# A change to a kernel

A Trainium2 kernel in Tile. Each change is traced through the code before it is run; then its result is given, and at the end why.

## The inputs

From the reference program:

~~~python
D_MODEL = 2048
BATCH = 1
SEQ = 512
DEPTH = 1
RMS_EPS = 1e-6
PLE_DIM = 256
SSD_HEAD_DIM = 64
SSD_INNER = D_MODEL
SSD_HEADS = SSD_INNER // SSD_HEAD_DIM
SSD_GROUPS = 4
SSD_STATE = 128
SSD_BC = SSD_GROUPS * SSD_STATE
SSD_CHUNK = 256
CONV_K = 4
CONV_CH = SSD_INNER + 2 * SSD_BC
POOL_WINDOWS = (2, 4, 8, 16)
POOL_WIDTH = D_MODEL
POOL_GROUPS = len(POOL_WINDOWS)
POOL_GROUP_W = POOL_WIDTH // POOL_GROUPS
ATTN_PATTERNS = ((128, 1), (512, 4), (2048, 16))
ATTN_HEAD_DIM = 128
ATTN_HEADS_PER_GROUP = 4
ATTN_HEADS = ATTN_HEADS_PER_GROUP * len(ATTN_PATTERNS)
ATTN_QKV_W = ATTN_HEADS * ATTN_HEAD_DIM
ATTN_OUT = ATTN_HEADS_PER_GROUP * ATTN_HEAD_DIM
ATTN_BLOCK = 128
N_BRANCHES = 3
IN_SIZES = (SSD_INNER, CONV_CH, SSD_HEADS,
            POOL_WIDTH, POOL_WIDTH,
            ATTN_QKV_W, ATTN_QKV_W, ATTN_QKV_W,
            ATTN_OUT,
            N_BRANCHES * D_MODEL)
N_IN = sum(IN_SIZES)
IN_SPLITS = tuple(int(s) for s in np.cumsum(IN_SIZES)[:-1])
~~~

The reference program's inputs, by name, type and shape:

~~~text
x: float32 [1, 512, 2048]
p: float32 [1, 1, 512, 256]
norm_g: float32 [1, 2048]
w_in: float32 [1, 2048, 20512]
conv_w: float32 [1, 4, 3072]
conv_b: float32 [1, 3072]
dt_bias: float32 [1, 32]
a_log: float32 [1, 32]
d_skip: float32 [1, 32]
ssd_norm_g: float32 [1, 2048]
w_br_ssd: float32 [1, 2048, 2048]
pool_w: float32 [1, 4, 512, 512]
pool_scale: float32 [1, 2048]
w_br_pool: float32 [1, 2048, 2048]
q_norm_g: float32 [1, 128]
k_norm_g: float32 [1, 128]
w_br_attn: float32 [1, 512, 2048]
w_out: float32 [1, 2048, 2048]
ple_norm_g: float32 [1, 2048]
w_ple_gate: float32 [1, 2048, 2048]
w_ple_proj: float32 [1, 256, 2048]
~~~

## The kernel

This version passes the check below.

~~~python
from collections import deque
from contextlib import ExitStack
import concourse.bass as bass
import concourse.tile as tile
from concourse import mybir
from concourse.masks import make_identity
from concourse._compat import with_exitstack
F32 = mybir.dt.float32
F32R = mybir.dt.float32r
AF = mybir.ActivationFunctionType
ALU = mybir.AluOpType
AX = mybir.AxisListType
PSUM = bass.MemoryType.PSUM
DRAM = bass.MemoryType.DRAM
L = 512
D = 2048
NT = 54
EPS = 1e-6
NEG = -3e38
SCALE = 128.0 ** -0.5
Z_SSD, XBC, BM, CM, DT = 0, 2048, 4096, 4608, 5120
U_POOL, Z_POOL, QO, KO, VO, Z_ATT, GATES = 5152, 7200, 9248, 10784, 12320, 13856, 14368
WINDOWS = (2, 4, 8, 16)
DIL = (1, 4, 4)
@with_exitstack
def hybrid_kernel(ctx: ExitStack, tc: tile.TileContext, x, p, norm_g, w_in, conv_w, conv_b, dt_bias, a_log,
                  d_skip, ssd_norm_g, w_br_ssd, pool_w, pool_scale, w_br_pool, q_norm_g, k_norm_g, w_br_attn,
                  w_out, ple_norm_g, w_ple_gate, w_ple_proj, out):
    nc = tc.nc
    V, A, G, PE = nc.vector, nc.scalar, nc.gpsimd, nc.tensor
    x, out = x[0], out[0]
    p, w_in, conv_w = p[0, 0], w_in[0], conv_w[0]
    w_br_ssd, pool_w, w_br_pool, w_br_attn = w_br_ssd[0], pool_w[0], w_br_pool[0], w_br_attn[0]
    w_out, w_ple_gate, w_ple_proj = w_out[0], w_ple_gate[0], w_ple_proj[0]
    const = ctx.enter_context(tc.tile_pool(name="const", bufs=1))
    big = ctx.enter_context(tc.tile_pool(name="big", bufs=2))
    tp = ctx.enter_context(tc.tile_pool(name="tp", bufs=NT))
    wp = ctx.enter_context(tc.tile_pool(name="wp", bufs=3))
    psum = ctx.enter_context(tc.tile_pool(name="psum", bufs=3, space=PSUM))
    dram = ctx.enter_context(tc.tile_pool(name="dram", bufs=1, space=DRAM))
    ctx.enter_context(tc.manual_schedule())
    def T(name="t", dtype=F32):
        return tp.tile([128, L], dtype, name=name, tag="t")
    def PS():
        return psum.tile([128, L], F32, name="ps", tag="s", bufs=3)
    def PG():
        return psum.tile([128, L], F32, name="pg", tag="g", bufs=5)
    def rows(t):
        return slice(t * 128, (t + 1) * 128)
    tasks, other = deque(), deque()
    now = {"t": 0}
    def step(q):
        while q:
            try:
                next(q[0])
                return
            except StopIteration:
                q.popleft()
    def tick():
        now["t"] += 1
        step(tasks)
        step(other)
    def flush():
        while tasks or other:
            tick()
    def fresh(t0, n):
        while now["t"] < t0 + n:
            yield
    plan, raws, parts = [], {}, {}
    state = {"dma": 0, "split": 0}
    EARLY = 6
    def load(n):
        while state["dma"] <= n and state["dma"] < len(plan):
            src, k, c = plan[state["dma"]]
            t = wp.tile([128, k, c], F32, name="raw", tag="raw", bufs=2)
            nc.sync.dma_start(out=t, in_=src.rearrange("(k p) c -> p k c", p=128))
            raws[state["dma"]] = t
            state["dma"] += 1
    def split(n):
        while state["split"] <= n and state["split"] < len(plan):
            i = state["split"]
            load(i)
            r = raws.pop(i)
            _, k, c = plan[i]
            if c == 32:
                hl = wp.tile([128, k, 2 * c], F32R, name="hi", tag="hi")
                A.copy(hl[:, :, 0:c], r)
                V.tensor_sub(hl[:, :, c:], r, hl[:, :, 0:c].bitcast(F32))
                parts[i] = hl
            else:
                hi = wp.tile([128, k, c], F32R, name="hi", tag="hi")
                lo = wp.tile([128, k, c], F32R, name="lo", tag="lo")
                A.copy(hi, r)
                (G if 1 < i < EARLY else V).tensor_tensor(lo, r, hi.bitcast(F32), op=ALU.subtract)
                parts[i] = (hi, lo)
            state["split"] += 1
            load(i + 2)
    jobs = []
    def product(ps, lh, ll, rh, rl, first, last):
        PE.matmul(ps, lhsT=lh, rhs=rh, start=first, stop=False)
        PE.matmul(ps, lhsT=lh, rhs=rl, start=False, stop=False)
        PE.matmul(ps, lhsT=ll, rhs=rh, start=False, stop=last)
    def job_a(w, c0, kn, xk, evac, pre=None, post=None):
        es = []
        for e in range(kn // 2):
            plan.append((w[e * 256:(e + 1) * 256, c0:c0 + L], 2, L))
            es.append(len(plan) - 1)
        def run():
            ps = {}
            for e, idx in enumerate(es):
                split(idx + (1 if idx < 4 else 2))
                hi, lo = parts.pop(idx)
                for t in range(4):
                    if e == 0:
                        ps[t] = PG()
                    for k in range(2):
                        kt = 2 * e + k
                        xh, xl = xk(kt, t)
                        product(ps[t], xh, xl, hi[:, k], lo[:, k], kt == 0, kt == kn - 1)
                if e == len(es) - 1:
                    for t in range(4):
                        evac(t, ps[t])
                    if post:
                        post()
                tick()
        jobs.append((pre, run))
    def job_b(w, c0, kn, xk, evac, pre=None, post=None, tiles=2):
        es = []
        for e in range(kn // 4):
            plan.append((w[e * 512:(e + 1) * 512, c0:c0 + tiles * 128], 4, tiles * 128))
            es.append(len(plan) - 1)
        def run():
            ps = {}
            for e, idx in enumerate(es):
                split(idx + 2)
                hi, lo = parts.pop(idx)
                for n in range(tiles):
                    if e == 0:
                        ps[n] = PG()
                    for k in range(4):
                        kt = 4 * e + k
                        xh, xl = xk(kt)
                        product(ps[n], hi[:, k, rows(n)], lo[:, k, rows(n)], xh, xl, kt == 0, kt == kn - 1)
                if e == len(es) - 1:
                    for n in range(tiles):
                        evac(n, ps[n])
                    if post:
                        post()
                tick()
        jobs.append((pre, run))
    def hook(f):
        jobs.append((f, lambda: None))
    ident = const.tile([128, 128], F32, name="ident")
    make_identity(nc, ident)
    cols = const.tile([128, 188], F32, name="cols")
    SG, PSC, PLG, CB, QK, CW, DSK = 0, 16, 32, 48, 72, 76, 172
    small = const.tile([128, 160], F32, name="small")
    small_at = {"n": 0}
    def sm(n):
        a = small_at["n"]
        small_at["n"] += n
        assert small_at["n"] <= 160
        return small[:, a:a + n]
    ss16, rt16 = sm(16), sm(16)
    ss16b, rt16b = sm(16), sm(16)
    scr16, scr16b = sm(16), sm(16)
    def rsqrt(dst, src, tmp, inv_n):
        V.tensor_scalar(src, src, inv_n, EPS, op0=ALU.mult, op1=ALU.add)
        A.activation(tmp, src, AF.Sqrt)
        V.reciprocal(dst, tmp)
        V.tensor_mul(tmp, dst, dst)
        V.tensor_mul(tmp, tmp, src)
        V.tensor_scalar(tmp, tmp, -0.5, 1.5, op0=ALU.mult, op1=ALU.add)
        V.tensor_mul(dst, dst, tmp)
    def split_to(hi, lo, src):
        A.copy(hi, src)
        V.tensor_sub(lo, src, hi.bitcast(F32))
    def split_scaled(hi, lo, ps, col):
        A.activation(hi, ps, AF.Identity, scale=col)
        V.scalar_tensor_tensor(lo, ps, col, hi.bitcast(F32), op0=ALU.mult, op1=ALU.subtract)
    def row_bcast(ap1, n, off=0):
        return bass.AP(tensor=ap1.tensor, offset=ap1.offset + off, ap=[[0, 128], [1, n]])
    ple_d = dram.tile([L, D], F32, name="ple_d")
    pT = {}
    def load_p():
        pt = []
        for i in range(2):
            t = T("p")
            nc.sync.dma_start(out=t.rearrange("q (t c) -> q t c", t=2),
                              in_=p[i * 256:(i + 1) * 256, :].rearrange("(t q) c -> q t c", q=128))
            pt.append(t)
        return pt
    xt = [[T("x") for _ in range(4)] for _ in range(4)]
    def load_xt(t):
        for j in range(4):
            nc.sync.dma_start(out=xt[t][j], in_=x[rows(t), j * L:(j + 1) * L])
    def load_columns():
        va, vb = T("va"), T("vb")
        V.memset(va[0:80, 0:128], 0.0)
        for o, ap, n in ((SG, ssd_norm_g, 16), (PSC, pool_scale, 16), (PLG, ple_norm_g, 16), (CB, conv_b, 24),
                         (QK, q_norm_g, 1), (QK + 1, k_norm_g, 1)):
            G.dma_start(out=va[o:o + n, 0:128], in_=ap[0].rearrange("(r c) -> r c", c=128))
        G.dma_start(out=vb[0:96, 0:128], in_=conv_w.rearrange("k (r c) -> (k r) c", c=128))
        for i in range(2):
            G.dma_start(out=cols[64 * i:64 * i + 64, DSK:DSK + 16],
                        in_=bass.AP(tensor=d_skip.tensor, offset=d_skip.offset + i, ap=[[0, 64], [2, 16]]))
        yield
        yield
        ps = PS()
        PE.transpose(ps[:, 0:76], va[0:76, 0:128], ident[0:76, 0:76])
        PE.transpose(ps[:, 128:224], vb[0:96, 0:128], ident[0:96, 0:96])
        V.tensor_copy(cols[:, 0:76], ps[:, 0:76])
        V.tensor_copy(cols[:, CW:CW + 96], ps[:, 128:224])
        V.tensor_mul(cols[:, QK + 2:QK + 3], cols[:, QK:QK + 1], cols[:, QK + 1:QK + 2])
    def col(o):
        return cols[:, o:o + 1]
    Hh = big.tile([128, 16, L], F32R, name="hh", tag="H")
    Hl = big.tile([128, 16, L], F32R, name="hl", tag="H")
    HT = [Hh, Hl]
    gb = []
    def warm(n):
        ps = PG()
        for _ in range(n):
            PE.matmul(ps[:, 0:128], lhsT=ident, rhs=ident, start=True, stop=True)
    def start():
        grow = T("grow")
        nc.sync.dma_start(out=grow[0:4], in_=norm_g.rearrange("o (r c) -> (o r) c", c=L))
        pt = load_p()
        load(0)
        load_xt(0)
        load(1)
        load_xt(1)
        load_xt(2)
        A.activation(scr16[:, 0:1], ident[:, 0:1], AF.Sqrt)
        def g_rows(j):
            ps = PG()
            PE.matmul(ps, lhsT=ident[0:4, j:j + 1].to_broadcast([4, 128]), rhs=grow[0:4], start=True, stop=True)
            gb.append(T("gb"))
            A.copy(gb[j], ps)
        warm(4)
        for kt in range(2):
            ps = PS()
            for t in range(4):
                c = (t % 2) * 256 + kt * 128
                PE.transpose(ps[:, rows(t)], pt[t // 2][:, c:c + 128], ident)
            pT[kt] = T("ph", F32R), T("pl", F32R)
            split_to(*pT[kt], ps)
        split(0)
        g_rows(0)
        g_rows(1)
        for j in range(2, 4):
            gb.append(T("gb"))
            G.dma_start(out=gb[j], in_=row_bcast(norm_g, L, j * L))
        load_xt(3)
    def x_sq(t):
        for j in range(4):
            sq = T("sq")
            A.activation(sq, xt[t][j], AF.Square, accum_out=ss16[:, 4 * t + j:4 * t + j + 1])
    def x_scale(t):
        V.tensor_reduce(rt16b[:, t:t + 1], ss16[:, 4 * t:4 * t + 4], axis=AX.X, op=ALU.add)
        rsqrt(rt16[:, t:t + 1], rt16b[:, t:t + 1], scr16[:, t:t + 1], 1.0 / D)
        for j in range(4):
            if j >= 2:
                G.tensor_scalar(xt[t][j], xt[t][j], rt16[:, t:t + 1], 1.0, op0=ALU.mult, op1=ALU.mult)
                G.tensor_tensor(xt[t][j], xt[t][j], gb[j], op=ALU.mult)
            else:
                V.scalar_tensor_tensor(xt[t][j], xt[t][j], rt16[:, t:t + 1], gb[j], op0=ALU.mult, op1=ALU.mult)
    def x_turn(t):
        for j in range(4):
            ps = PS()
            for k in range(4):
                PE.transpose(ps[:, rows(k)], xt[t][j][:, rows(k)], ident)
            pv = ps.rearrange("q (k c) -> q k c", k=4)
            hv, lv = Hh[:, 4 * j:4 * j + 4, rows(t)], Hl[:, 4 * j:4 * j + 4, rows(t)]
            A.copy(hv, pv)
            V.tensor_sub(lv, pv, hv.bitcast(F32))
    def x_norm():
        split(2)
        x_scale(1)
        x_sq(2)
        yield
        x_turn(0)
        split(3)
        x_scale(2)
        x_sq(3)
        yield
        x_turn(1)
        split(4)
        x_scale(3)
        yield
        x_turn(2)
        x_turn(3)
    def hk(kt):
        return HT[0][:, kt], HT[1][:, kt]
    def hkt(kt, t):
        return HT[0][:, kt, rows(t)], HT[1][:, kt, rows(t)]
    def ple_evac(j):
        def f(t, ps):
            o = T("ple")
            if t % 4:
                V.tensor_copy(o, ps)
            else:
                A.copy(o, ps)
            nc.sync.dma_start(out=ple_d[rows(t), j * L:(j + 1) * L], in_=o)
        return f
    hook(start)
    hook(lambda: (x_sq(0), split(1), x_scale(0), x_sq(1)))
    hook(lambda: tasks.append(x_norm()))
    for j in range(4):
        job_a(w_ple_proj, j * L, 2, lambda kt, t: (pT[kt][0][:, rows(t)], pT[kt][1][:, rows(t)]), ple_evac(j))
    hook(flush)
    hook(lambda: tasks.append(load_columns()))
    qT, kT, vv, oo, stat = {}, {}, {}, {}, {}
    masks = {}
    def make_masks():
        m = T("mask")
        masks["t"] = m
        G.memset(m, 0.0)
        G.affine_select(out=m[:, 0:128], in_=m[:, 0:128], compare_op=ALU.is_ge, fill=NEG, base=0,
                        pattern=[[1, 128]], channel_multiplier=-1)
        G.affine_select(out=m[:, 128:256], in_=m[:, 128:256], compare_op=ALU.is_ge, fill=NEG, base=0,
                        pattern=[[-1, 128]], channel_multiplier=1)
        G.affine_select(out=m[:, 256:384], in_=m[:, 256:384], compare_op=ALU.is_ge, fill=NEG, base=0,
                        pattern=[[-1, 128]], channel_multiplier=1)
        v = m[:, 384:388]
        V.tensor_reduce(v, ident.rearrange("q (a c) -> q c a", c=4), axis=AX.X, op=ALU.max)
        V.tensor_scalar(v, v, -NEG, NEG, op0=ALU.mult, op1=ALU.add)
        mv = m[:, 256:384].rearrange("q (a c) -> q a c", c=4)
        V.tensor_tensor(mv, mv, v[:, None, :].to_broadcast([128, 32, 4]), op=ALU.min)
    def qk_evac(raw, ss):
        def f(t, ps):
            q, sq = T("q"), T("sq")
            A.copy(q, ps)
            G.tensor_tensor(sq, q, q, op=ALU.mult)
            V.tensor_reduce(ss[:, 4 * t:4 * t + 4], sq.rearrange("q (h d) -> q h d", h=4), axis=AX.X, op=ALU.add)
            raw[t] = q
        return f
    def qk_norm(gi, raw, ss, rt, tmp, dst, is_k):
        rsqrt(rt, ss, tmp, 1.0 / 128)
        for t in range(4):
            qv = raw[t].rearrange("q (h d) -> q h d", h=4)
            V.tensor_mul(qv, qv, rt[:, 4 * t:4 * t + 4][:, :, None].to_broadcast([128, 4, 128]))
        yield
        yield
        r = DIL[gi]
        for h in range(4):
            ps = PS()
            for t in range(4):
                PE.transpose(ps[:, rows(t)], raw[t][:, rows(h)], ident)
            o = T("kT" if is_k else "qT")
            ov, iv = o, ps
            if r > 1:
                ov = o.rearrange("q (r i) -> q i r", r=r)
                iv = ps.rearrange("q (i r) -> q i r", r=r)
            if is_k:
                A.activation(ov, iv, AF.Identity, scale=col(QK + 2))
            else:
                A.copy(ov, iv)
            dst[gi, h] = o
            if h % 2 == 1:
                yield
    def attn_core(gi, t0):
        yield from fresh(t0, 2)
        nm, den = stat[gi]
        r = DIL[gi]
        for h in range(4):
            oo[gi, h] = T("o")
        for b in range(4):
            wide = gi == 0 and b > 0
            kw = 256 if wide else 128
            nh = L // kw
            k0 = (b - 1) * 128 if wide else b * 128
            if gi == 2:
                mask = masks["t"][:, 256:384]
            elif wide:
                mask = masks["t"][:, 0:256]
            else:
                mask = masks["t"][:, 128:256]
            es = []
            mx = sm_mx[:, 0:4]
            for z in range(4 // nh):
                ps = PS()
                for hh in range(nh):
                    h = z * nh + hh
                    PE.matmul(ps[:, hh * kw:(hh + 1) * kw], lhsT=qT[gi, h][:, rows(b)],
                              rhs=kT[gi, h][:, k0:k0 + kw], start=True, stop=True)
                e = T("e")
                ev = e.rearrange("q (h k) -> q h k", h=nh)
                V.tensor_add(ev, ps.rearrange("q (h k) -> q h k", h=nh),
                             mask[:, None, :].to_broadcast([128, nh, kw]))
                V.tensor_reduce(mx[:, z * nh:(z + 1) * nh], ev, axis=AX.X, op=ALU.max)
                es.append(e)
            V.tensor_scalar(nm[:, 4 * b:4 * b + 4], mx, -SCALE, None, op0=ALU.mult)
            for z in range(4 // nh):
                for hh in range(nh):
                    c = 4 * b + z * nh + hh
                    ev = es[z][:, hh * kw:(hh + 1) * kw]
                    A.activation(ev, ev, AF.Exp, bias=nm[:, c:c + 1], scale=SCALE, accum_out=den[:, c:c + 1])
            yield
            ets = []
            for z in range(4 // nh):
                ps = PS()
                for i in range(4):
                    PE.transpose(ps[:, rows(i)], es[z][:, rows(i)], ident)
                et = T("et")
                if z == 0:
                    A.copy(et, ps)
                else:
                    V.tensor_copy(et, ps)
                ets.append(et)
            yield
            ps = PS()
            for h in range(4):
                z, hh = divmod(h, nh)
                nk = kw // 128
                for kb in range(nk):
                    PE.matmul(ps[:, rows(h)], lhsT=vv[gi, k0 // 128 + kb][:, rows(h)],
                              rhs=ets[z][:, rows(hh * nk + kb)], start=kb == 0, stop=kb == nk - 1)
            for h in range(4):
                if gi == 0:
                    ov, iv = oo[gi, h][:, rows(b)], ps[:, rows(h)]
                else:
                    ov, iv = oo[gi, h].rearrange("q (i r) -> q r i", r=4)[:, b], ps[:, rows(h)]
                if h % 2:
                    V.tensor_copy(ov, iv)
                else:
                    A.copy(ov, iv)
            yield
        if gi == 2:
            other.append(combine())
    sm_mx = sm(4)
    for gi in range(3):
        stat[gi] = (sm(16), sm(16)) if gi == 0 else None
    st_more = const.tile([128, 64], F32, name="st_more")
    stat[1] = (st_more[:, 0:16], st_more[:, 16:32])
    stat[2] = (st_more[:, 32:48], st_more[:, 48:64])
    hook(make_masks)
    def v_perm(gi):
        def f(kt, t):
            if gi == 0:
                return hkt(kt, t)
            return tuple(HT[i][:, kt].rearrange("q (i r) -> q r i", r=4)[:, t] for i in range(2))
        return f
    def v_evac(gi):
        def f(t, ps):
            v = T("v")
            if t % 2:
                V.tensor_copy(v, ps)
            else:
                A.copy(v, ps)
            vv[gi, t] = v
        return f
    def attention(gi):
        rq, rk = {}, {}
        job_a(w_in, QO + gi * L, 16, hkt, qk_evac(rq, ss16),
              post=lambda: tasks.append(qk_norm(gi, rq, ss16, rt16, scr16, qT, False)))
        job_a(w_in, KO + gi * L, 16, hkt, qk_evac(rk, ss16b),
              post=lambda: tasks.append(qk_norm(gi, rk, ss16b, rt16b, scr16b, kT, True)))
        job_a(w_in, VO + gi * L, 16, v_perm(gi), v_evac(gi), post=lambda: tasks.append(attn_core(gi, now["t"])))
    for gi in range(3):
        attention(gi)
    zs_att, Ya = {}, {}
    def za_evac(j):
        def f(n, ps):
            z = T("za")
            A.activation(z, ps, AF.Silu)
            zs_att[2 * j + n] = z
        return f
    w_d = dram.tile([12, L], F32, name="w_d")
    def combine():
        rw = {}
        for gi in range(3):
            r = DIL[gi]
            for s in range(2):
                ps = PS()
                for b in range(4):
                    PE.transpose(ps[0:4, rows(b)], stat[gi][s][:, 4 * b:4 * b + 4], ident)
                o = T("st")
                ov, iv = o[0:4], ps[0:4]
                if r > 1:
                    ov = ov.rearrange("q (i r) -> q r i", r=r)
                    iv = iv.rearrange("q (r i) -> q r i", r=r)
                A.copy(ov, iv)
                rw[gi, s] = o
            yield
        m = T("mn")
        V.tensor_tensor(m[0:4], rw[0, 0][0:4], rw[1, 0][0:4], op=ALU.min)
        V.tensor_tensor(m[0:4], m[0:4], rw[2, 0][0:4], op=ALU.min)
        for gi in range(3):
            V.tensor_sub(rw[gi, 0][0:4], m[0:4], rw[gi, 0][0:4])
            A.activation(rw[gi, 0][0:4], rw[gi, 0][0:4], AF.Exp)
            G.tensor_tensor(rw[gi, 1][0:4], rw[gi, 0][0:4], rw[gi, 1][0:4], op=ALU.mult)
        yield
        z = rw[0, 1]
        V.tensor_add(z[0:4], z[0:4], rw[1, 1][0:4])
        V.tensor_add(z[0:4], z[0:4], rw[2, 1][0:4])
        for i in range(4):
            V.reciprocal(z[0:4, rows(i)], z[0:4, rows(i)])
            yield
        for gi in range(3):
            V.tensor_mul(rw[gi, 0][0:4], rw[gi, 0][0:4], z[0:4])
            G.dma_start(out=w_d[4 * gi:4 * gi + 4, :], in_=rw[gi, 0][0:4])
        yield
        yield
        for h in range(4):
            for gi in range(3):
                wb = T("wb")
                nc.sync.dma_start(out=wb, in_=row_bcast(w_d, L, (4 * gi + h) * L))
                rw[gi, h, "b"] = wb
            yield
            for gi in range(3):
                (V if gi == 0 else G).tensor_tensor(oo[gi, h], oo[gi, h], rw[gi, h, "b"], op=ALU.mult)
            yield
            o = oo[0, h]
            V.tensor_add(o, o, oo[1, h])
            V.tensor_add(o, o, oo[2, h])
            V.tensor_mul(o, o, zs_att[h])
            Ya[h] = o
    for j in range(2):
        job_b(w_in, Z_ATT + j * 256, 16, hk, za_evac(j))
    conv = {}
    def conv_evac(ct0):
        def f(n, ps):
            ct = ct0 + n
            a = T("cv")
            A.activation(a, ps, AF.Identity, bias=col(CB + ct), scale=col(CW + 72 + ct))
            for s in range(1, 4):
                V.scalar_tensor_tensor(a[:, s:], ps[:, :L - s], col(CW + (3 - s) * 24 + ct), a[:, s:],
                                       op0=ALU.mult, op1=ALU.add)
            A.activation(a, a, AF.Silu)
            conv[ct] = a
        return f
    dts = {}
    acT_d = dram.tile([128, 128], F32, name="acT_d")
    eaT_d = dram.tile([128, 128], F32, name="eaT_d")
    def dt_prep():
        d0 = T("dt0")
        dts["bias"], dts["a"] = d0[:, 0:32], d0[:, 32:64]
        dts["d0"] = d0
        for o, ap in ((0, dt_bias), (32, a_log)):
            nc.sync.dma_start(out=d0[:, o:o + 32], in_=row_bcast(ap, 32))
        A.activation(dts["a"], dts["a"], AF.Exp)
        c = T("tri")
        dts["c"] = c
        G.memset(c, 1.0)
        G.affine_select(out=c[:, 0:128], in_=c[:, 0:128], compare_op=ALU.is_ge, fill=0.0, base=0,
                        pattern=[[1, 128]], channel_multiplier=-1)
        dts["tri"], dts["one"] = c[:, 0:128], c[:, 128:256]
    hook(dt_prep)
    def dt_evac(ps):
        o = T("dtf")
        A.copy(o[0:64], ps[0:64])
        other.append(dt_task(o))
    def dt_task(o):
        d1, d2 = T("dt1"), T("dt2")
        d0 = dts["d0"]
        dt, da, acum, ea = (d1[:, rows(i)] for i in range(4))
        dec, etot, t1, t2 = (d2[:, rows(i)] for i in range(4))
        t3, t4 = d0[:, rows(1)], d0[:, rows(2)]
        dts.update(dt=dt, acum=acum, ea=ea, dec=dec, etot=etot)
        yield
        yield
        ps = PS()
        for c in range(4):
            PE.transpose(ps[:, c * 64:c * 64 + 64], o[0:64, rows(c)], ident[0:64, 0:64])
        cv = lambda a: a.rearrange("q (c h) -> q c h", c=4)
        bc = lambda a: a[:, None, :].to_broadcast([128, 4, 32])
        pv = ps[:, 0:256].rearrange("q (c s h) -> q c s h", c=4, s=2)
        V.tensor_tensor(cv(t1), pv[:, :, 0], bc(dts["bias"]), op=ALU.add)
        V.tensor_tensor(cv(t1), pv[:, :, 1], cv(t1), op=ALU.add)
        V.scalar_tensor_tensor(t2, t1, -1.0, t1, op0=ALU.mult, op1=ALU.max)
        A.activation(t2, t2, AF.Exp, scale=-1.0)
        yield
        V.tensor_scalar(t3, t2, 2.0, None, op0=ALU.add)
        V.reciprocal(t4, t3)
        V.tensor_mul(t2, t2, t4)
        V.tensor_mul(t3, t2, t2)
        yield
        V.tensor_scalar(t4, t3, 1.0 / 17, None, op0=ALU.mult)
        for k in (15, 13, 11, 9, 7, 5, 3):
            V.scalar_tensor_tensor(t4, t4, 1.0 / k, t3, op0=ALU.add, op1=ALU.mult)
        yield
        V.scalar_tensor_tensor(t4, t4, 1.0, t2, op0=ALU.add, op1=ALU.mult)
        V.tensor_scalar(t1, t1, 0.0, None, op0=ALU.max)
        V.scalar_tensor_tensor(dt, t4, 2.0, t1, op0=ALU.mult, op1=ALU.add)
        V.scalar_tensor_tensor(cv(da), cv(dt), -1.0, bc(dts["a"]), op0=ALU.mult, op1=ALU.mult)
        yield
        yield
        ps = PS()
        PE.matmul(ps[:, 0:128], lhsT=dts["tri"], rhs=da, start=True, stop=True)
        PE.matmul(ps[:, 128:256], lhsT=dts["one"], rhs=da, start=True, stop=True)
        V.tensor_copy(acum, ps[:, 0:128])
        A.activation(ea, ps[:, 0:128], AF.Exp)
        A.activation(etot, ps[:, 128:256], AF.Exp)
        V.tensor_sub(dec, ps[:, 128:256], acum)
        A.activation(dec, dec, AF.Exp)
        yield
        yield
        ps = PS()
        PE.transpose(ps[:, 0:128], acum, ident)
        PE.transpose(ps[:, 128:256], ea, ident)
        V.tensor_copy(t1, ps[:, 0:128])
        V.tensor_copy(t2, ps[:, 128:256])
        G.dma_start(out=acT_d[:, :], in_=t1)
        G.dma_start(out=eaT_d[:, :], in_=t2)
    btok, cbm = {}, {}
    def ssd_prep(t0):
        yield from fresh(t0, 2)
        for j in range(4):
            bt, ct = conv[16 + j], conv[20 + j]
            ps = PS()
            for c in range(4):
                PE.transpose(ps[:, rows(c)], bt[:, rows(c)], ident)
            btok[j] = T("btok")
            A.copy(btok[j], ps)
            ps = PS()
            for c in range(4):
                PE.matmul(ps[:, rows(c)], lhsT=bt[:, rows(c)], rhs=ct[:, rows(c)], start=True, stop=True)
            cbm[j] = T("cbm")
            V.tensor_mul(cbm[j].rearrange("q (c l) -> q c l", c=4), ps.rearrange("q (c l) -> q c l", c=4),
                         dts["tri"][:, None, :].to_broadcast([128, 4, 128]))
            yield
    bcs, bc_at = {}, {"n": 0}
    def load_bc(n):
        while bc_at["n"] <= min(n, 15):
            j, c = divmod(bc_at["n"], 4)
            b = [T("bc"), T("bc")]
            r = c * 32 + 8 * j
            for i in range(2):
                nc.sync.dma_start(out=b[i], in_=row_bcast(acT_d, L, (r + 4 * i) * 128))
            if c > 0:
                e = T("eb")
                for i in range(2):
                    nc.sync.dma_start(out=e[64 * i:64 * i + 64].rearrange("q (r l) -> q r l", r=4),
                                      in_=bass.AP(tensor=eaT_d.tensor, offset=eaT_d.offset + (r + i) * 128,
                                                  ap=[[0, 64], [256, 4], [1, 128]]))
                b.append(e)
            bcs[bc_at["n"]] = b
            bc_at["n"] += 1
    def ssd_core(j, t0):
        S = None
        hv = lambda a: a.rearrange("q (h d) -> q h d", h=8)
        def hb(name, c):
            return dts[name][:, c * 32 + 8 * j:c * 32 + 8 * j + 8][:, :, None].to_broadcast([128, 8, 64])
        st = {}
        def front(c):
            load_bc(4 * j + c + 2)
            bc = bcs.pop(4 * j + c)
            ps = PS()
            for k in range(4):
                PE.transpose(ps[:, rows(k)], conv[4 * j + k][:, rows(c)], ident)
            xtok, xdt, xdec = T("xtok"), T("xdt"), None
            A.copy(xtok, ps)
            G.tensor_tensor(hv(xdt), hv(xtok), hb("dt", c), op=ALU.mult)
            if c < 3:
                xdec = T("xdec")
                G.tensor_tensor(hv(xdec), hv(xdt), hb("dec", c), op=ALU.mult)
            for i in range(2):
                for h in range(4):
                    n = c * 32 + 8 * j + 4 * i + h
                    V.tensor_scalar(bc[i][:, rows(h)], bc[i][:, rows(h)], dts["acum"][:, n:n + 1], 0.0,
                                    op0=ALU.subtract, op1=ALU.min)
                A.activation(bc[i], bc[i], AF.Exp)
            st[c] = (bc, xdt, xdec)
        load_bc(4 * j)
        yield from fresh(t0, 2)
        front(0)
        yield
        for c in range(4):
            if c < 3:
                front(c + 1)
                yield
            bc, xdt, xdec = st.pop(c)
            for i in range(2):
                bv = bc[i].rearrange("q (h l) -> q h l", h=4)
                V.tensor_mul(bv, bv, cbm[j][:, rows(c)][:, None, :].to_broadcast([128, 4, 128]))
            if c > 0:
                po = PS()
                for k in range(4):
                    PE.matmul(po[:, rows(k)], lhsT=S[:, rows(k)], rhs=conv[20 + j][:, rows(c)],
                              start=True, stop=True)
                y = bc[2]
                V.tensor_mul(y, po, y)
            if c < 3:
                pst = PS()
                PE.matmul(pst, lhsT=btok[j][:, rows(c)], rhs=xdec, start=True, stop=True)
                if c == 0:
                    S = T("S")
                    V.tensor_copy(S, pst)
                else:
                    V.tensor_mul(hv(S), hv(S), hb("etot", c))
                    V.tensor_add(S, S, pst)
            yield
            pd = PS()
            for h in range(8):
                q = slice(64 * (h % 2), 64 * (h % 2) + 64)
                PE.matmul(pd[q, rows(h // 2)], lhsT=xdt[:, h * 64:h * 64 + 64], rhs=bc[h // 4][:, rows(h % 4)],
                          start=True, stop=True)
            if c > 0:
                V.tensor_add(y, y, pd)
            else:
                y = pd
            for k in range(4):
                o = conv[4 * j + k][:, rows(c)]
                V.scalar_tensor_tensor(o, o, col(DSK + 4 * j + k), y[:, rows(k)], op0=ALU.mult, op1=ALU.add)
            ssd_done[j] = c
            yield
    ssd_done = {}
    dt_job_entry = len(plan)
    plan.append((w_in[:, DT:DT + 32], 16, 32))
    def dt_run():
        split(dt_job_entry + 2)
        hl = parts.pop(dt_job_entry)
        ps = PG()
        for kt in range(16):
            xh, xl = hk(kt)
            PE.matmul(ps[0:64], lhsT=hl[:, kt], rhs=xh, start=kt == 0, stop=False)
            PE.matmul(ps[0:64], lhsT=hl[:, kt], rhs=xl, start=False, stop=kt == 15)
        dt_evac(ps)
        tick()
    jobs.append((None, dt_run))
    for ct in range(16, 24, 2):
        job_b(w_in, XBC + ct * 128, 16, hk, conv_evac(ct),
              post=(lambda: tasks.append(ssd_prep(now["t"]))) if ct == 22 else None)
    for j in range(4):
        for i in range(2):
            ct = 4 * j + 2 * i
            job_b(w_in, XBC + ct * 128, 16, hk, conv_evac(ct),
                  post=(lambda j=j: tasks.append(ssd_core(j, now["t"]))) if i else None)
    Y, Yh, Yl, sq_sum = conv, {}, {}, {}
    def z_evac(kt0):
        def f(n, ps):
            kt = kt0 + n
            assert ssd_done[kt // 4] == 3
            z = T("zs")
            A.activation(z, ps, AF.Silu)
            y = Y[kt]
            V.tensor_mul(y, y, z)
            A.activation(z, y, AF.Square)
            if kt == 0:
                sq_sum["t"] = z
            else:
                G.tensor_tensor(sq_sum["t"], sq_sum["t"], z, op=ALU.add)
        return f
    for kt in range(0, 16, 2):
        job_b(w_in, Z_SSD + kt * 128, 16, hk, z_evac(kt))
    def y_norm():
        yield
        s, r, v = sq_sum["t"], T("r"), T("v")
        ps = PS()
        PE.matmul(ps, lhsT=dts["one"], rhs=s, start=True, stop=True)
        V.tensor_scalar(v, ps, 1.0 / D, EPS, op0=ALU.mult, op1=ALU.add)
        A.activation(s, v, AF.Sqrt)
        for i in range(4):
            V.reciprocal(r[:, rows(i)], s[:, rows(i)])
        V.tensor_mul(s, r, r)
        V.tensor_mul(s, s, v)
        V.tensor_scalar(s, s, -0.5, 1.5, op0=ALU.mult, op1=ALU.add)
        V.tensor_mul(r, r, s)
        yield
        for k0 in range(0, 16, 3):
            ks = range(k0, min(k0 + 3, 16))
            for kt in ks:
                V.scalar_tensor_tensor(Y[kt], Y[kt], col(SG + kt), r, op0=ALU.mult, op1=ALU.mult)
            for kt in ks:
                Yh[kt], Yl[kt] = T("yh", F32R), T("yl", F32R)
                A.copy(Yh[kt], Y[kt])
                (V if kt % 3 == 0 else G).tensor_tensor(Yl[kt], Y[kt], Yh[kt].bitcast(F32), op=ALU.subtract)
            yield
    hook(lambda: tasks.append(y_norm()))
    m, gs, done = {}, {}, {i: 0 for i in range(16)}
    def gate_job(br, f):
        def ev(n, ps):
            g = T("g")
            A.activation(g, ps, AF.Sigmoid)
            gs[2 * f + n] = g
        job_b(w_in, GATES + br * D + f * 256, 16, hk, ev)
    def br_job(w, kn, xk, f, first, pre=None):
        def ev(n, ps):
            i = 2 * f + n
            done[i] += 1
            g = gs.pop(i)
            V.tensor_mul(g, g, ps)
            if first:
                m[i] = g
            else:
                G.tensor_tensor(m[i], m[i], g, op=ALU.add)
        job_b(w, f * 256, kn, xk, ev, pre=pre)
    def merge(br, w, kn, xk, first, pre=None, after_gates=None):
        gate_job(br, 0)
        for f in range(8):
            if f < 7:
                gate_job(br, f + 1)
            if f == 6 and after_gates:
                hook(after_gates)
            br_job(w, kn, xk, f, first, pre=pre if f == 0 else None)
    merge(0, w_br_ssd, 16, lambda kt: (Yh[kt], Yl[kt]), True, pre=flush)
    Yah = {}
    def ya_split():
        for h in range(4):
            a, b = T("yah", F32R), T("yal", F32R)
            split_to(a, b, Ya[h])
            Yah[h] = (a, b)
            yield
    hook(lambda: tasks.append(ya_split()))
    merge(2, w_br_attn, 4, lambda kt: Yah[kt], False, pre=flush)
    inv = const.tile([128, 16], F32, name="inv")
    def make_inv():
        for t in range(16):
            G.memset(inv[:, t:t + 1], 1.0 / (t + 1))
    hook(make_inv)
    Yp, Yph = {}, {}
    def pool_group(g):
        w = WINDOWS[g]
        u, zp, pl = {}, {}, {}
        def u_evac(i):
            def f(n, ps):
                u[2 * i + n] = T("u")
                A.copy(u[2 * i + n], ps)
            return f
        def pooled():
            for k in range(4):
                s = u[k]
                d = 1
                while d < w:
                    s2 = T("s")
                    V.tensor_copy(s2[:, 0:d], s[:, 0:d])
                    V.tensor_add(s2[:, d:], s[:, d:], s[:, :L - d])
                    s = s2
                    d *= 2
                q = T("q")
                V.scalar_tensor_tensor(q, s, 1.0 / w, u[k], op0=ALU.mult, op1=ALU.subtract)
                V.tensor_mul(s[:, 0:w - 1], s[:, 0:w - 1], inv[:, 0:w - 1])
                V.tensor_sub(q[:, 0:w - 1], s[:, 0:w - 1], u[k][:, 0:w - 1])
                a, b = T("plh", F32R), T("pll", F32R)
                split_to(a, b, q)
                pl[k] = (a, b)
                yield
        def zp_evac(i):
            def f(n, ps):
                zp[2 * i + n] = T("zp")
                A.activation(zp[2 * i + n], ps, AF.Silu)
            return f
        def lin_evac(i):
            def f(n, ps):
                k = 2 * i + n
                kt = 4 * g + k
                V.scalar_tensor_tensor(zp[k], ps, col(PSC + kt), zp[k], op0=ALU.mult, op1=ALU.mult)
                Yp[kt] = zp[k]
            return f
        for i in range(2):
            job_b(w_in, U_POOL + g * L + i * 256, 16, hk, u_evac(i),
                  post=(lambda: tasks.append(pooled())) if i else None)
        for i in range(2):
            job_b(w_in, Z_POOL + g * L + i * 256, 16, hk, zp_evac(i))
        for i in range(2):
            job_b(pool_w[g], i * 256, 4, lambda kt: pl[kt], lin_evac(i), pre=flush)
    for g in range(4):
        pool_group(g)
    def yp_split():
        for kt in range(16):
            a, b = T("yph", F32R), T("ypl", F32R)
            split_to(a, b, Yp[kt])
            Yph[kt] = (a, b)
            if kt % 2:
                yield
    hook(lambda: tasks.append(yp_split()))
    MT = {}
    def m_split():
        for i in range(16):
            assert done[i] == 3
            split_to(MT["h"][:, i], MT["l"][:, i], m[i])
            if i % 2:
                yield
    def after_gates():
        MT["h"] = big.tile([128, 16, L], F32R, name="mh", tag="H")
        MT["l"] = big.tile([128, 16, L], F32R, name="ml", tag="H")
        tasks.append(m_split())
    merge(1, w_br_pool, 16, lambda kt: Yph[kt], False, pre=flush, after_gates=after_gates)
    hook(flush)
    xn, Xh, Xl = {}, {}, {}
    def load_x(j):
        for t in range(4):
            xn[t, j] = T("xn")
            nc.sync.dma_start(out=xn[t, j], in_=x[rows(t), j * L:(j + 1) * L])
    def wo_evac(j):
        def f(t, ps):
            V.tensor_add(xn[t, j], xn[t, j], ps)
            sq = T("sq")
            A.activation(sq, xn[t, j], AF.Square, accum_out=ss16[:, 4 * t + j:4 * t + j + 1])
        return f
    def xn_task(j):
        yield
        for k in range(4):
            kt = 4 * j + k
            ps = PS()
            for t in range(4):
                PE.transpose(ps[:, rows(t)], xn[t, j][:, rows(k)], ident)
            Xh[kt], Xl[kt] = T("xh", F32R), T("xl", F32R)
            split_scaled(Xh[kt], Xl[kt], ps, col(PLG + kt))
            if k == 1:
                yield
        if j == 3:
            V.tensor_reduce(rt16b[:, 0:4], ss16.rearrange("q (t j) -> q t j", t=4), axis=AX.X, op=ALU.add)
            rsqrt(rt16[:, 0:4], rt16b[:, 0:4], scr16[:, 0:4], 1.0 / D)
    for j in range(4):
        job_a(w_out, j * L, 16, lambda kt, t: (MT["h"][:, kt, rows(t)], MT["l"][:, kt, rows(t)]), wo_evac(j),
              pre=lambda j=j: load_x(j), post=lambda j=j: tasks.append(xn_task(j)))
    ple = {}
    def load_ple(j):
        for t in range(4):
            ple[t] = T("ple")
            nc.sync.dma_start(out=ple[t], in_=ple_d[rows(t), j * L:(j + 1) * L])
    def gate_evac(j):
        def f(t, ps):
            s = T("sg")
            n = 2 if j == 3 and t == 3 else 1
            w = L // n
            for i in range(n):
                c = slice(i * w, (i + 1) * w)
                A.activation(s[:, c], ps[:, c], AF.Sigmoid, scale=rt16[:, t:t + 1])
                V.tensor_mul(s[:, c], s[:, c], ple[t][:, c])
                V.tensor_add(xn[t, j][:, c], xn[t, j][:, c], s[:, c])
                eng = nc.sync if j == 3 else G
                eng.dma_start(out=out[rows(t), j * L + i * w:j * L + (i + 1) * w], in_=xn[t, j][:, c])
        return f
    for j in range(4):
        job_a(w_ple_gate, j * L, 16, lambda kt, t: (Xh[kt][:, rows(t)], Xl[kt][:, rows(t)]), gate_evac(j),
              pre=(lambda j=j: load_ple(j)))
    for pre, run in jobs:
        if pre:
            pre()
        run()
    flush()
_INS = ['x', 'p', 'norm_g', 'w_in', 'conv_w', 'conv_b', 'dt_bias', 'a_log', 'd_skip', 'ssd_norm_g', 'w_br_ssd',
        'pool_w', 'pool_scale', 'w_br_pool', 'q_norm_g', 'k_norm_g', 'w_br_attn', 'w_out', 'ple_norm_g',
        'w_ple_gate', 'w_ple_proj']
_OUTS = [((1, 512, 2048), 'float32')]
def kernel(**inputs):
    import numpy as _np
    import concourse.bacc as _bacc
    import concourse.tile as _tile
    from concourse import mybir as _mybir
    from concourse.bass_utils import run_bass_kernel_spmd as _run
    nc = _bacc.Bacc("TRN2", target_bir_lowering=False, num_devices=1)
    arrays, args = {}, []
    for name in _INS:
        a = _np.ascontiguousarray(inputs[name])
        arrays[f"in_{name}_dram"] = a
        args.append(nc.dram_tensor(f"in_{name}_dram", a.shape, _mybir.dt.from_np(a.dtype), kind="ExternalInput").ap())
    for i, (shape, dtype) in enumerate(_OUTS):
        dt = _mybir.dt.from_np(_np.dtype(dtype))
        args.append(nc.dram_tensor(f"out_{i}_dram", shape, dt, kind="ExternalOutput").ap())
    with _tile.TileContext(nc) as tc:
        hybrid_kernel(tc, *args)
    r = _run(nc, [arrays], core_ids=[0])
    got = tuple(r.results[0][f"out_{i}_dram"] for i in range(len(_OUTS)))
    return got[0]
~~~

## The check

Each version is built for the chip and then run in the instruction-level simulator with its race detector on. The run must end, and the outputs must be finite and agree with the reference within bounds. A version can fail by a data race, a semaphore race, a deadlock, NaN or inf, wrong values, a read of memory that it has not written, or a refusal by the build. The simulator fills memory that was never written with NaN and refuses most reads of bytes that still belong to an earlier tile. Tile gives a tile its slot at its first write; tiles of one tag take their slots in the order in which the code first writes them, while other ready work may be reordered; a deadlock over slots is found when the kernel is built. The race detector takes semaphore waits and drains, with what follows from them, as order. Queue order serves between TensorE's matmuls and transposes, except in the row-tile case below; on another engine it does not order a compute instruction's write after an earlier compute instruction's read, whatever the distance. It also counts as data races, when nothing orders them, two engines on one PSUM bank and 32-partition quadrant, reads included; two matmuls from different row tiles of one tiling mode into one bank and quadrant; and two Pool instructions in which different Q7 cores both read or both write the same 16 partitions, the cores being counted from each operand's start partition. A wait on an engine's compute instruction covers its earlier compute instructions. Most reads of SBUF or PSUM bytes last written under another tensor's name are refused, padding included.

## Change 1, to the kernel above

~~~diff
--- before.py
+++ after.py
@@ -14,7 +14,7 @@
 DRAM = bass.MemoryType.DRAM
 L = 512
 D = 2048
-NT = 54
+NT = 52
 EPS = 1e-6
 NEG = -3e38
 SCALE = 128.0 ** -0.5
@@ -72,7 +72,7 @@
     def load(n):
         while state["dma"] <= n and state["dma"] < len(plan):
             src, k, c = plan[state["dma"]]
-            t = wp.tile([128, k, c], F32, name="raw", tag="raw", bufs=2)
+            t = wp.tile([128, k, c], F32, name="raw", tag="raw", bufs=3)
             nc.sync.dma_start(out=t, in_=src.rearrange("(k p) c -> p k c", p=128))
             raws[state["dma"]] = t
             state["dma"] += 1
@@ -94,7 +94,7 @@
                 (G if 1 < i < EARLY else V).tensor_tensor(lo, r, hi.bitcast(F32), op=ALU.subtract)
                 parts[i] = (hi, lo)
             state["split"] += 1
-            load(i + 2)
+            load(i + 3)
     jobs = []
     def product(ps, lh, ll, rh, rl, first, last):
         PE.matmul(ps, lhsT=lh, rhs=rh, start=first, stop=False)
@@ -862,7 +862,7 @@
             a, b = T("yph", F32R), T("ypl", F32R)
             split_to(a, b, Yp[kt])
             Yph[kt] = (a, b)
-            if kt % 2:
+            if kt % 3 == 2:
                 yield
     hook(lambda: tasks.append(yp_split()))
     MT = {}
@@ -913,14 +913,13 @@
             nc.sync.dma_start(out=ple[t], in_=ple_d[rows(t), j * L:(j + 1) * L])
     def gate_evac(j):
         def f(t, ps):
-            s = T("sg")
             n = 2 if j == 3 and t == 3 else 1
             w = L // n
             for i in range(n):
                 c = slice(i * w, (i + 1) * w)
-                A.activation(s[:, c], ps[:, c], AF.Sigmoid, scale=rt16[:, t:t + 1])
-                V.tensor_mul(s[:, c], s[:, c], ple[t][:, c])
-                V.tensor_add(xn[t, j][:, c], xn[t, j][:, c], s[:, c])
+                A.activation(ps[:, c], ps[:, c], AF.Sigmoid, scale=rt16[:, t:t + 1])
+                V.tensor_mul(ple[t][:, c], ps[:, c], ple[t][:, c])
+                V.tensor_add(xn[t, j][:, c], xn[t, j][:, c], ple[t][:, c])
                 eng = nc.sync if j == 3 else G
                 eng.dma_start(out=out[rows(t), j * L + i * w:j * L + (i + 1) * w], in_=xn[t, j][:, c])
         return f
~~~

### Trace

1. The hunks, in the diff's order.
 - `NT = 52`: tag `t` of pool `tp` loses two [128, 512] fp32 slots.
 - Tag `raw` in `wp` goes from 2 to 3 buffers.
 - `load(i + 3)` replaces `load(i + 2)` in `split`.
 - `yp_split` yields after kt = 2, 5, 8, 11, 14 instead of after odd kt.
 - `gate_evac` drops the `sg` tile. The sigmoid is written in place into `ps`, the product goes into `ple[t]`, and `xn` adds `ple[t]`.

2. Space. A `t` slot is 512*4 = 2048 bytes per partition, so the pool shrinks by 4096. A `raw` slot is at most 2*512*4 = 4*256*4 = 4096 bytes; the dt entry is only 16*32*4 = 2048. One more raw slot adds 4096, so the net is 0 bytes.

3. Prefetch: can a raw DMA wait on something behind it? In `start`, `load(0)` and `load(1)` take slots 0 and 1. `split(0)` emits its copy and subtract, then `load(3)` issues raw 2 into slot 2 and raw 3 into slot 0. Raw 3 waits only on the readers of raw 0, already written. For a middle i, raws i+1 and i+2 are pending and raw i+3 takes raw i's slot after both its readers. At the end `state["dma"] < len(plan)` stops the loop. `load_xt(3)` sits on sync behind raw 3, and `split(0)` needs nothing from `xt[3]`. Every wait points backwards in code order.

4. Does any phase need more than 52 `t` tiles? Start with `yp_split`. Its queue is empty when appended, since `pre=flush` ran before the last linear jobs. Live then: 16 `m` and 16 `Yp`. Each `gate_job` has 4 ticks, and its evacuation precedes the fourth. Steps: tick 1 does kt 0-2, tick 2 does 3-5, tick 3 does 6-8, tick 4 does 9-11 with 2 gate tiles live, tick 5 does 12-14, tick 6 does 15 and ends. At kt 15: 16 + 30 + `Yp[15]` + 2 new + 2 gates = 51. At the eighth tick's evacuation: 16 + 32 + 4 gates = 52. The old yield put kt 15 after that evacuation, at 53. The new one fits exactly.

5. Rest of `merge(1, ...)`. For f = 1, `gate_job(2)` evacuates while gates 1 live. Gates 0 were released by the Pool add into `m`, written earlier. The count stays 52. `after_gates` uses pool `big`, not tag `t`.

6. `merge(0, ...)`. `Yh`/`Yl` hold 32 and `Ya` holds 4. During f = 6, `gate_job(7)` evacuates with `m` at 12, gates 6 at 2 and gates 7 at 2: 32 + 4 + 16 = 52. Is another tile alive? The mask ended with attention, `dts["c"]` and `sq_sum["t"]` end in `y_norm`, `r` ends with the last scaling, and the C, `btok` and `cbm` tiles end with the SSD cores. Exactly 52. `ya_split` allocates only after the last `Yh` matmul is written.

7. SSD phase. Count ticks from the post of `attn_core(2)`. `dt_task` runs 10-19, `combine` 19-37, core 0 34-46, core 1 47-58, core 2 from 59.
 - Tick 36: conv 8, broadcasts 2+3+3+3 = 11, xtok/xdt/xdec 5, btok and cbm 8, oo 6, zs 1, wb 3, dt tiles and tri 3: 45.
 - Tick 54: conv 14, broadcasts 11, x tiles 4, S 1, btok/cbm 6, C 3, dt 3, Ya 4: 46.
 - Tick 63: 16 + 11 + 5 + 1 + 4 + 2 + 3 + 4 + `sq_sum` 1 = 47.
 All are below 52.

8. Pooling and attention. Pool group 3 has 16 `m`, 12 `Yp`, at most 4 `u`, 8 `pl`, 4 `zp` and about 3 temporaries: 47. Attention with `attn_core(1)` has mask 1, oo 8, q/k/v 12, raw 4, e and et 4: 29. Both fit.

9. Tail. `xn` reaches 16 and `Xh`/`Xl` 32. `load_ple(0)` adds 4: 52, with `sg` gone. Before, `sg` made 53. In `wo_evac(3)` the `sq` tile meets only 16 + 24. `load_ple(1)` needs four slots; old `ple` tiles have their last readers, the mul and the add, in the code before it. Fits exactly.

10. Legality of the new operands. `A.activation(ps, ps, ...)` reads and writes fp32 PSUM; the Trainium skill's PSUM page allows ScalarE 4-byte writes there. `V.tensor_mul(ple, ps, ple)` has one PSUM input, under the limit of one per VectorE instruction. `ple[t]` is fully written by the sync DMA before the mul, and `ps` by the matmuls. Writing `ple[t]` in place is elementwise over identical ranges.

11. PSUM bank. For j = 3, t = 3, n = 2: does VectorE reading `ps[:, 0:256]` overlap ScalarE rewriting `ps[:, 256:512]` in the same bank? Disjoint columns still collide, as the skill's PSUM page warns. Tile orders any two engines on one bank within a tensor, so the second activation waits for the first mul. `PG` has 5 banks and a job holds 4; the next job's `start=True` matmul into a reused bank waits for the mul, its last reader, written earlier. The left-over `has_written` bits are cleared by `start=True`.

12. Values. sigmoid(ps*rt)*ple + x is unchanged arithmetic. `ple[t]` is not used again after the add. `yp_split` still covers all 16 kt, and the flush precedes `br_job` 0.

13. Forecast. The riskiest point is the slot count, 52 of 52 in three phases; it closes through the `kt % 3 == 2` schedule and the missing `sg`. The riskiest new access is the half-bank sigmoid at j = 3, t = 3, closed by bank-level dependencies on `ps`. No fault was found, so the version should pass.

Verdict before the run: it passes the check (chance of passing: 90 in 100).

### Result

The version passed the check.

## Why change 1 passed

A near version deadlocked:

~~~text
DeadlockException: Deadlock detected!
Tile raw_13828 (needed by I-13829, InstDMACopy from kernel.py::76) is waiting for a slot of tag 'raw' (without tag= or offset=, a tile's tag is its name) of pool 'wp' (bufs=3); all of that tag's slots are held by raw_13710, raw_13748, raw_13786.
[cut]
~~~

From that version to this one:

~~~diff
--- before.py
+++ after.py
@@ -863,5 +863,5 @@
             split_to(a, b, Yp[kt])
             Yph[kt] = (a, b)
-            if kt % 2:
+            if kt % 3 == 2:
                 yield
     hook(lambda: tasks.append(yp_split()))
~~~

The tightest place is `yp_split` against the gate jobs of `merge(1, ...)`. Each `gate_job` is four ticks, and its evacuation comes before the fourth. With `if kt % 3 == 2`, the split takes ticks 1 to 6. At kt 15 there are 16 `m`, 30 finished halves, `Yp[15]`, 2 new tiles and 2 gates: 51. `gate_job(1)` then evacuates before tick 8 at 16 + 32 + 4 = 52, exactly `NT`.

With `if kt % 2`, kt 14 and 15 run in tick 8, after that evacuation. At kt 15: 16 + 30 + 1 + 2 + 4 = 53. No slot comes free, because the gates are released only by `br_job` 0 and `br_job` 1, and their matmuls need `Yph[15]`. The rule, that a tile gets its slot at first write in code order, is the check's.

The message names tag `raw`, not `t`. The link is likely this: the 53rd tile is `ypl`, written by VectorE in `split_to`. The subtracts that release the three raw tiles are VectorE work queued behind it, so the next weight DMA finds all three held.

The passing kernel had the same yield and the same 53, but `NT = 54`. The other full phases, `merge(0, ...)` and the tail without `sg`, recount to 52 each.

On a chip. No chip run of this version is shown, and a pass in the simulator leaves that open.

The trace in hindsight. Step 4 decided it. It recounts to 51 at kt 15 and 52 at the evacuation, and it already gave 53 for the old yield, which the near run fits. Step 8 is false in "e and et 4" for `attn_core(1)`: `wide` is false there, `nh` is 4 and `4 // nh` is 1, so there is one `e` and one `et`, and the sum is 27 rather than 29. The slack is large, so nothing turns on it. The sums in steps 2, 6, 7 and 9 hold. Step 11 rests on bank-level ordering by Tile; the result settles it for the simulator's race detector only. The pass also settles the doubts about the third raw buffer and the three phases at 52.

To carry over. When a pool is cut to its exact peak, count live tiles tick by tick where a background task allocates beside job evacuations, since moving one yield can decide whether its last tiles come before or after tiles that only a later, dependent job frees.
